# A change to a kernel

A Trainium2 kernel in raw Bass for eight cores. Each change is traced through the code before it is run; then its result is given, and at the end why.

## The inputs

From the reference program:

~~~python
D_MODEL = 1024
BATCH = 8
SEQ = 2048
DEPTH = 1
GRID_W = 64
CTX_LEN = 256
LRU_WIDTH = D_MODEL
LRU_HEADS = 8
LRU_HEAD_DIM = LRU_WIDTH // LRU_HEADS
CONV_WIDTH = 4
CONV_PAD_LEFT = 1
LRU_C = 8.0
SGU_WIDTH = D_MODEL
SGU_GROUPS = 8
SGU_GROUP_DIM = SGU_WIDTH // SGU_GROUPS
CHUNK = 128
D_MIX = LRU_WIDTH + SGU_WIDTH
D_IN = 2 * LRU_WIDTH + 3 * SGU_WIDTH
NORM_EPS = 1e-6
LN_EPS = 1e-5
def setup_inputs(seed: int = 0) -> dict:
    key = jax.random.key(seed)
    ks = jax.random.split(key, 24)
    nrm = jax.random.normal
    a_c = jax.random.uniform(ks[13], (DEPTH, 2, LRU_WIDTH), minval=0.9, maxval=0.999)
    s = a_c ** (1.0 / LRU_C)
    return {
        "x": nrm(ks[0], (BATCH, SEQ, D_MODEL)),
        "c": nrm(ks[1], (BATCH, D_MODEL)),
        "ctx": nrm(ks[2], (BATCH, CTX_LEN, D_MODEL)),
        "c_ctx": nrm(ks[3], (D_MODEL,)),
        "ada_w": nrm(ks[4], (DEPTH, D_MODEL, 3 * D_MODEL)) * (0.5 * D_MODEL ** -0.5),
        "ada_b": 0.01 * nrm(ks[5], (DEPTH, 3 * D_MODEL)),
        "norm_g": 1.0 + 0.05 * nrm(ks[6], (DEPTH, D_MODEL)),
        "w_in": nrm(ks[7], (DEPTH, D_MODEL, D_IN)) * D_MODEL ** -0.5,
        "conv_w": nrm(ks[8], (DEPTH, CONV_WIDTH, LRU_WIDTH)) * CONV_WIDTH ** -0.5,
        "conv_b": 0.01 * nrm(ks[9], (DEPTH, LRU_WIDTH)),
        "lru_wa": nrm(ks[10], (DEPTH, 2, LRU_HEADS, LRU_HEAD_DIM, LRU_HEAD_DIM)) * LRU_HEAD_DIM ** -0.5,
        "lru_ba": 0.01 * nrm(ks[11], (DEPTH, 2, LRU_HEADS, LRU_HEAD_DIM)),
        "lru_wx": nrm(ks[12], (DEPTH, 2, LRU_HEADS, LRU_HEAD_DIM, LRU_HEAD_DIM)) * LRU_HEAD_DIM ** -0.5,
        "lru_bx": 0.01 * nrm(ks[14], (DEPTH, 2, LRU_HEADS, LRU_HEAD_DIM)),
        "lru_lambda": jnp.log(s) - jnp.log1p(-s),
        "sgu_ln_g": 1.0 + 0.05 * nrm(ks[15], (DEPTH, SGU_WIDTH)),
        "sgu_ln_b": 0.01 * nrm(ks[16], (DEPTH, SGU_WIDTH)),
        "sgu_w": nrm(ks[17], (DEPTH, SGU_GROUPS, CHUNK, CHUNK)) * (0.5 * CHUNK ** -0.5),
        "sgu_b": 1.0 + 0.1 * nrm(ks[18], (DEPTH, SGU_GROUPS, CHUNK)),
        "w_out": nrm(ks[19], (DEPTH, D_MIX, D_MODEL)) * D_MIX ** -0.5,
        "final_g": 1.0 + 0.05 * nrm(ks[20], (D_MODEL,)),
    }
~~~

## The kernel

This version passes the check below. Parts that the changes do not touch are left out, as marked.

~~~python
import contextlib
import numpy as np
import concourse.bass as bass
import concourse.mybir as mybir
from concourse.bass_utils import run_bass_kernel_spmd
from concourse.alu_op_type import AluOpType as ALU
F32 = mybir.dt.float32
BF16 = mybir.dt.bfloat16
AF = mybir.ActivationFunctionType
D = 1024
T = 2048
C = 256
TT = T + C
NCORES = 8
P_CT, P_ADAB, P_NG, P_CW, P_CB, P_BA, P_BX, P_LAM, P_LNG, P_LNB = 0, 16, 40, 48, 80, 88, 104, 120, 136, 144
NPAR = 152
Q_CS, Q_MODX, Q_MODC, Q_GMX, Q_GMC, Q_E1, Q_SP, Q_CL, Q_CH, Q_HBA, Q_HBX, Q_NEGH = 0, 16, 32, 48, 56, 64, 80, 96, 112, 128, 144, 160
NDER = 168
XP = 2314
X0 = 260
XO = 259
NV = 2307
NB = 2308
NQ = 2310
def k3(t, n):
    return t.rearrange("p (k n) -> p k n", n=n)
def build_nc():
    nc = bass.Bass("TRN2", target_bir_lowering=False)
    def din(name, shape):
        return nc.dram_tensor(name, list(shape), F32, kind="ExternalInput").ap()
    x_d = din("x", [T, D])
    ctx_d = din("ctx", [C, D])
# ... lines 33 to 39 left out
    wout_d = din("w_out", [2 * D, D])
# ... lines 41 to 45 left out
    lamT_d = din("lamT", [128, 16])
# ... lines 47 to 50 left out
    out_d = nc.dram_tensor("out", [T, D], F32, kind="ExternalOutput").ap()
    winv = win_d.rearrange("(k p) n -> p k n", p=128)
    woutv = wout_d.rearrange("(k p) n -> p k n", p=128)
    adawv = adaw_d.rearrange("(k p) n -> p k n", p=128)
    wgv = wg_d.rearrange("p (q h j) -> p q h j", q=4, h=8)
    yspill_d = nc.dram_tensor("yspill", [6, 128, T], BF16).ap()
    gx_d = nc.dram_tensor("gx_sc", [128, D], F32).ap()
    with contextlib.ExitStack() as es:
        def sb(stack, name, cols, dt):
            return stack.enter_context(nc.sbuf_tensor(name, [128, cols], dt))
        def sem(name):
            return es.enter_context(nc.semaphore(name))
        par = sb(es, "par", NPAR, F32)
        der = sb(es, "der", NDER, F32)
# ... lines 65 to 67 left out
        xmT = sb(es, "xmT", 8 * XP, BF16)
        V = sb(es, "V", 8 * T, BF16)
        W16 = sb(es, "W16", 8 * 1024, BF16)
# ... lines 71 to 75 left out
        ps = es.enter_context(nc.psum_tensor("ps", [128, 4096], F32))
        with contextlib.ExitStack() as s1:
            adaW = sb(s1, "adaW", 8 * 2048, BF16)
# ... lines 79 to 92 left out
        ident = ystg[:, 0:256].bitcast(F32)
        ones_b = ystg[:, 256:384]
        csbf = ystg[:, 384:400]
        stat = ystg[:, 512:704].bitcast(F32)
        csb = ystg[:, T:T + 1024]
        junk = ystg[:, T + 1024:T + 2048]
        bgrep = sp
# ... lines 100 to 103 left out
        wol = [t[:, 0:2048].bitcast(BF16) for t in (ti0, ti1)]
# ... lines 105 to 108 left out
        d_ct, d_modpar, d_lam, d_gbias, d_conv, d_ln, d_bg, d_sb, d_fg = [sem(n) for n in (
            "d_ct", "d_modpar", "d_lam", "d_gbias", "d_conv", "d_ln", "d_bg", "d_sb", "d_fg")]
        d_xin = [sem("d_xin%d" % i) for i in range(6)]
        d_ada = [sem("d_ada%d" % i) for i in range(3)]
        d_wv, d_ws, d_rx, d_rgb, d_ru, d_rga = [sem(n) for n in ("d_wv", "d_ws", "d_rx", "d_rgb", "d_ru", "d_rga")]
        d_wg = [sem("d_wg%d" % i) for i in range(2)]
        d_wos, d_wol = sem("d_wos"), [sem("d_wol%d" % i) for i in range(2)]
        d_sp = [sem("d_sp%d" % i) for i in range(2)]
        d_yr = sem("d_yr")
        d_gxs, d_gxl = sem("d_gxs"), sem("d_gxl")
        d_xr = [sem("d_xr%d" % i) for i in range(4)]
        d_out = [sem("d_out%d" % i) for i in range(4)]
        g_idz, g_ident, g_ones, g_negh, g_pad, g_rstd, g_vrs, g_ors = [sem(n) for n in (
            "g_idz", "g_ident", "g_ones", "g_negh", "g_pad", "g_rstd", "g_vrs", "g_ors")]
        a_cs, a_e1, a_sp, a_ssq, a_xm, a_gv, a_tap, a_gb, a_u, a_ga, a_gate, a_a, a_a2, a_sq, a_osq = [sem(n) for n in (
            "a_cs", "a_e1", "a_sp", "a_ssq", "a_xm", "a_gv", "a_tap", "a_gb", "a_u", "a_ga", "a_gate", "a_a", "a_a2", "a_sq", "a_osq")]
        v_cst, v_csb, v_mod, v_gm, v_ms, v_xs, v_xm, v_gx, v_bt, v_bst, v_mv, v_ve, v_vh = [sem(n) for n in (
            "v_cst", "v_csb", "v_mod", "v_gm", "v_ms", "v_xs", "v_xm", "v_gx", "v_bt", "v_bst", "v_mv", "v_ve", "v_vh")]
        v_cv, v_xcb, v_w, v_u, v_h, v_hs, v_y, v_gg, v_mx, v_fin, v_og, v_ox, v_oms, v_of = [sem(n) for n in (
            "v_cv", "v_xcb", "v_w", "v_u", "v_h", "v_hs", "v_y", "v_gg", "v_mx", "v_fin", "v_og", "v_ox", "v_oms", "v_of")]
        p_mod, p_tr, p_v, p_gx, p_bt, p_xa, p_gb, p_u, p_ga, p_mix, p_gate, p_o = [sem(n) for n in (
            "p_mod", "p_tr", "p_v", "p_gx", "p_bt", "p_xa", "p_gb", "p_u", "p_ga", "p_mix", "p_gate", "p_o")]
        GPIECES = ((0, 1024), (1024, 2048), (2048, NV))
# ... lines 132 to 138 left out
        def role(h, j):
            return (h + j) % 4
# ... lines 141 to 154 left out
        def freed_by(kind, h, i):
            return {"v": (a_gv, h + 1), "bt": (v_bt, 8), "gx": (v_gx, 1), "xa": (v_cv, 9 * h + 3 * i + 3), "gb": (a_gb, 2 * h + i + 1),
                    "u": (a_u, 2 * h + i + 1), "ga": (a_ga, 2 * h + i + 1), "mix": (v_fin, 2 * h + i + 1), "g": (a_gate, 12 * h + i + 1)}[kind]
        def fpair(kind, h, i):
            return fat[(kind, h, i)] * 1024
        def pslice(c0, n):
            return ps[:, c0:c0 + n]
        def sync_program(e):
            e.dma_start(out=par[:, P_CT:P_CT + 16], in_=cT_d[:, :]).then_inc(d_ct, 16)
            e.dma_start(out=par[:, P_ADAB:P_ADAB + 24], in_=adabT_d[:, :]).then_inc(d_modpar, 16)
            e.dma_start(out=par[:, P_NG:P_NG + 8], in_=ngT_d[:, :]).then_inc(d_modpar, 16)
            for t in range(18):
                b6 = t % 6
                src = ctx_d[t * 128:(t + 1) * 128, :] if t < 2 else x_d[(t - 2) * 128:(t - 1) * 128, :]
                if t == 4:
                    e.wait_ge(d_ada[1], 16)
                if t >= 6:
                    e.wait_ge(v_xs, t - 5)
                e.dma_start(out=xin[:, b6 * D:(b6 + 1) * D], in_=src).then_inc(d_xin[b6], 16)
                if t == 3:
                    e.dma_start(out=par[:, P_LAM:P_LAM + 16], in_=lamT_d[:, :]).then_inc(d_lam, 16)
                    e.dma_start(out=par[:, P_BA:P_BA + 16], in_=baT_d[:, :]).then_inc(d_gbias, 16)
                    e.dma_start(out=par[:, P_BX:P_BX + 16], in_=bxT_d[:, :]).then_inc(d_gbias, 16)
                    e.dma_start(out=par[:, P_CW:P_CW + 32], in_=cwT_d[:, :]).then_inc(d_conv, 16)
                    e.dma_start(out=par[:, P_CB:P_CB + 8], in_=cbT_d[:, :]).then_inc(d_conv, 16)
                    e.dma_start(out=par[:, P_LNG:P_LNG + 8], in_=lngT_d[:, :]).then_inc(d_ln, 16)
                    e.dma_start(out=par[:, P_LNB:P_LNB + 8], in_=lnbT_d[:, :]).then_inc(d_ln, 16)
                    e.dma_start(out=sbrep, in_=sbrep_d[:, :]).then_inc(d_sb, 16)
                    e.dma_start(out=bgrep[:], in_=bgrep_d[:, :]).then_inc(d_bg, 16)
            e.wait_ge(v_gx, 1)
            e.dma_start(out=gx_d[:, :], in_=gxt).then_inc(d_gxs, 16)
            for h in range(6):
                e.wait_ge(v_y, h + 1)
                e.dma_start(out=yspill_d[h], in_=Yh[h]).then_inc(d_sp[h % 2], 16)
            e.wait_ge(d_gxs, 16)
            e.wait_ge(d_sp[0], 48)
            e.wait_ge(d_sp[1], 48)
            e.wait_ge(p_u, 16)
            for h in range(6):
                e.dma_start(out=Yfin[h], in_=yspill_d[h]).then_inc(d_yr, 16)
            e.wait_ge(v_fin, 16)
            e.wait_ge(v_u, 15)
            e.dma_start(out=gxb, in_=gx_d[:, :]).then_inc(d_gxl, 16)
            e.dma_start(out=fgb, in_=fgrep_d[:, :]).then_inc(d_fg, 16)
            for tg in range(20):
                if tg < 16:
                    if tg == 2:
                        e.wait_ge(v_h, 30)
                    if tg >= 4:
                        e.wait_ge(a_osq, tg - 3)
                    e.dma_start(out=xrb[tg % 4], in_=x_d[tg * 128:(tg + 1) * 128, :]).then_inc(d_xr[tg % 4], 16)
                if tg >= 4:
                    to = tg - 4
                    e.wait_ge(v_of, to + 1)
                    e.dma_start(out=out_d[to * 128:(to + 1) * 128, :], in_=xnb[to % 4]).then_inc(d_out[to % 4], 16)
            for i in range(4):
                e.wait_ge(d_out[i], 16 * 4)
        def load_slice(e, slot, col, sem_):
            e.dma_start(out=k3(wr[:, slot * 1024:(slot + 1) * 1024], 128), in_=winv[:, :, col:col + 128]).then_inc(sem_, 16)
        def load_wg(e, h):
            e.dma_start(out=k3(wg2[:, (h % 2) * 512:(h % 2 + 1) * 512], 128), in_=wgv[:, :, h, :]).then_inc(d_wg[h % 2], 16)
        def pool_program(e):
            for sl in range(2):
                e.dma_start(out=k3(adaW[:], 2048)[:, :, sl * 1024:(sl + 1) * 1024], in_=adawv[:, :, sl * 1024:(sl + 1) * 1024]).then_inc(d_ada[sl], 16)
            e.dma_start(out=k3(W16[:], 1024), in_=winv[:, :, 3072:4096]).then_inc(d_wv, 16)
            load_slice(e, 0, 0, d_rx)
            e.memset(ident, 0.0).then_inc(g_idz)
            e.wait_ge(g_idz, 1)
            e.affine_select(out=ident, in_=ident, pattern=[[-1, 128]], compare_op=ALU.not_equal,
                            fill=1.0, base=0, channel_multiplier=1).then_inc(g_ident)
            e.memset(ones_b, 1.0).then_inc(g_ones)
            e.memset(der[:, Q_NEGH:Q_NEGH + 1], -0.5).then_inc(g_negh)
            xm3 = k3(xmT[:], XP)
            e.memset(xm3[:, :, 0:1], 0.0).then_inc(g_pad)
            e.memset(xm3[:, :, 1 + C:X0], 0.0).then_inc(g_pad)
            e.memset(xm3[:, :, X0 + T:XP], 0.0).then_inc(g_pad)
            e.wait_ge(g_negh, 1)
            for t in range(6):
                pool_rstd(e, t)
            e.dma_start(out=wsTb[:], in_=wsT_d[:, :]).then_inc(d_ws, 16)
            load_slice(e, 1, 4096, d_rgb)
            e.wait_ge(p_mod, 1)
            e.dma_start(out=k3(adaW[:, 0:8192], 1024), in_=adawv[:, :, 2048:3072]).then_inc(d_ada[2], 16)
            for g in range(1, 9):
                if g == 3:
                    load_wg(e, 0)
                    load_wg(e, 1)
                if g == 5:
# ... lines 243 to 255 left out
            for h in range(7):
# ... lines 257 to 267 left out
                    load_slice(e, 3, 1024 + (h + 2) * 128, d_rga)
                if h == 1:
                    e.dma_start(out=k3(W16[:], 1024), in_=woutv[:, 8:16, :]).then_inc(d_wos, 16)
            e.wait_ge(v_y, 7)
            for i in range(2):
                e.dma_start(out=k3(wol[i], 1024), in_=woutv[:, 4 * i:4 * i + 4, :]).then_inc(d_wol[i], 16)
            for tg in range(16):
                so = 64 + (tg % 4) * 4
                e.wait_ge(v_oms, tg + 1)
                e.tensor_tensor(out=st3[:, so + 2:so + 3], in0=st3[:, so + 1:so + 2], in1=der[:, Q_NEGH:Q_NEGH + 1], op=ALU.pow).then_inc(g_ors)
        def pool_rstd(e, t):
            e.wait_ge(v_ms, t + 1)
            e.tensor_tensor(out=stat[:, 48 + t:49 + t], in0=stat[:, 24 + t:25 + t], in1=der[:, Q_NEGH:Q_NEGH + 1], op=ALU.pow).then_inc(g_rstd)
        def pool_vrs(e, n):
            so = (n % 4) * 16
            e.wait_ge(v_ve, n + 1)
            e.tensor_tensor(out=st3[:, so + 15:so + 16], in0=st3[:, so + 14:so + 15], in1=der[:, Q_NEGH:Q_NEGH + 1], op=ALU.pow).then_inc(g_vrs)
        def act_tap(e, h, i):
            f0 = fpair("xa", h, i)
            e.wait_ge(p_xa, 3 * h + i + 1)
            if h >= 1 and i == 0:
                e.wait_ge(v_w, 2 * h)
            e.activation(out=xc[:, 770 * i:770 * i + 770].rearrange("p (b n) -> p b n", n=385),
                         in_=pslice(f0, 1024).rearrange("p (b n) -> p b n", n=512)[:, :, 1:386], func=AF.Identity,
                         scale=par[:, P_CW + h * 4 + 1:P_CW + h * 4 + 2], bias=par[:, P_CB + h:P_CB + h + 1]).then_inc(a_tap)
        def act_v(e, n):
            e.wait_ge(p_v, n + 1)
            if n >= 4:
                e.wait_ge(v_vh, n - 3)
            e.activation(out=gv[:, (n % 4) * D:(n % 4 + 1) * D], in_=pslice(fpair("v", n, 0), 1024), func=AF.Gelu_apprx_tanh).then_inc(a_gv)
        def act_gb(e, h, i):
            e.wait_ge(p_gb, 2 * h + i + 1)
            if h == 0:
                e.wait_ge(v_bt, 8)
                e.wait_ge(d_gxs, 16)
            else:
                e.wait_ge(v_fin, 2 * (h - 1) + i + 1)
            e.activation(out=gub[:, i * 1024:(i + 1) * 1024], in_=pslice(fpair("gb", h, i), 1024), func=AF.Silu).then_inc(a_gb)
        def act_u(e, h, i):
            e.wait_ge(p_u, 2 * h + i + 1)
            if h == 0 and i == 0:
                e.wait_ge(v_gx, 1)
            else:
                e.wait_ge(v_gg, 2 * h + i)
            e.activation(out=sp[:], in_=pslice(fpair("u", h, i), 1024), func=AF.Gelu_apprx_tanh).then_inc(a_u)
        def act_ga(e, h, i):
            e.wait_ge(p_ga, 2 * h + i + 1)
            if h >= 2 and i == 0:
                e.wait_ge(d_sp[h % 2], 16 * (h // 2))
            e.activation(out=Yh[h][:, i * 1024:(i + 1) * 1024], in_=pslice(fpair("ga", h, i), 1024), func=AF.Silu).then_inc(a_ga)
        def act_gate(e, h, gate, d, q):
            s = 2 * h + d
# ... lines 320 to 328 left out
            if gate == 1 and q == 0 and h >= 2:
                e.wait_ge(v_y, h - 1)
            e.activation(out=dst[:, c0:c1], in_=pslice(fpair("g", h, j), c1 - c0), func=AF.Tanh, scale=0.5,
                         bias=der[:, hbo + col:hbo + col + 1]).then_inc(a_gate)
        def act_a(e, h, d):
            s = 2 * h + d
            tr, a = trs[d], abs_[d]
            col = d * 8 + h
            e.wait_ge(a_gate, 12 * h + 3 * d + 9)
            if h >= 1:
                e.wait_ge(v_h, 2 * s - 2)
            e.activation(out=a[:, 0:NV], in_=tr[:, 0:NV], func=AF.Exp,
                         scale=der[:, Q_CH + col:Q_CH + col + 1], bias=der[:, Q_CH + col:Q_CH + col + 1]).then_inc(a_a)
        def act_a2(e, h, d):
            s = 2 * h + d
            tr = trs[d]
            col = d * 8 + h
            e.wait_ge(a_a, s + 1)
            e.activation(out=tr[:, 0:NV], in_=tr[:, 0:NV], func=AF.Exp,
                         scale=der[:, Q_CL + col:Q_CL + col + 1], bias=der[:, Q_CL + col:Q_CL + col + 1]).then_inc(a_a2)
        def act_root(e, h, d):
            s = 2 * h + d
            tr = trs[d]
            e.wait_ge(a_a2, s + 1)
            e.activation(out=tr[:, 0:NV], in_=tr[:, 0:NV], func=AF.Sqrt, scale=-0.25, bias=0.25).then_inc(a_sq)
        def act_sq(e, t):
            b6 = t % 6
            e.wait_ge(d_xin[b6], 16 * (t // 6 + 1))
            if t >= 1:
                e.wait_ge(a_ssq, t)
            e.activation(out=junk, in_=xin[:, b6 * D:(b6 + 1) * D], func=AF.Square, accum_out=stat[:, t:t + 1]).then_inc(a_ssq)
        def act_xm(e, gi):
            gmo, sho = (Q_GMC, Q_MODC) if gi == 0 else (Q_GMX, Q_MODX)
            o0 = 1 if gi == 0 else X0 + (gi - 1) * 256
            e.wait_ge(p_tr, 2 * gi + 2)
            if gi == 0:
                e.wait_ge(v_gm, 2)
            for k in range(4):
                e.activation(out=xmT[:, k * XP + o0:k * XP + o0 + 256], in_=pslice(k * 256, 256), func=AF.Identity,
                             scale=der[:, gmo + k:gmo + k + 1], bias=der[:, sho + k:sho + k + 1]).then_inc(a_xm)
        def act_program(e):
            e.wait_ge(d_ct, 16)
            e.activation(out=csbf, in_=par[:, P_CT:P_CT + 16], func=AF.Silu).then_inc(a_cs)
            for t in range(4):
                act_sq(e, t)
            e.wait_ge(d_lam, 16)
            e.activation(out=der[:, Q_E1:Q_E1 + 16], in_=par[:, P_LAM:P_LAM + 16], func=AF.Exp, scale=-1.0).then_inc(a_e1)
            e.wait_ge(a_e1, 1)
            e.activation(out=der[:, Q_SP:Q_SP + 16], in_=der[:, Q_E1:Q_E1 + 16], func=AF.Ln, bias=1.0, scale=1.0).then_inc(a_sp)
            act_xm(e, 0)
            for g in range(9):
                if g >= 2:
                    act_v(e, 2 * g - 3)
                if g == 5:
# ... lines 383 to 388 left out
                    act_sq(e, 2 * g + 5)
                if g <= 7:
                    act_xm(e, g + 1)
                if g >= 1:
                    act_v(e, 2 * g - 2)
            act_v(e, 15)
            act_tap(e, 0, 2)
            e.wait_ge(p_gx, 1)
            e.wait_ge(v_cst, 4)
            e.wait_ge(v_vh, 16)
            e.wait_ge(p_tr, 18)
            for h in range(8):
                act_ga(e, h, 0)
# ... lines 402 to 434 left out
            for tg in range(16):
                so = 64 + (tg % 4) * 4
                e.wait_ge(v_ox, tg + 1)
                e.activation(out=xrb[tg % 4], in_=xnb[tg % 4], func=AF.Square, accum_out=st3[:, so:so + 1]).then_inc(a_osq)
        def dve_conv(e, h, i):
            xcp = xc[:, 770 * i:770 * i + 770].rearrange("p (b n) -> p b n", n=385)
            src = pslice(fpair("xa", h, i), 1024).rearrange("p (b n) -> p b n", n=512)
            e.wait_ge(a_tap, 3 * h + i + 1)
            for j, tp in enumerate((0, 2, 3)):
                if j > 0:
                    e.wait_ge(v_cv, 9 * h + 3 * i + j)
                e.scalar_tensor_tensor(out=xcp, in0=src[:, :, tp:tp + 385], scalar=par[:, P_CW + h * 4 + tp:P_CW + h * 4 + tp + 1], in1=xcp,
                                       op0=ALU.mult, op1=ALU.add).then_inc(v_cv)
        def dve_cast(e, h):
            e.wait_ge(v_cv, 9 * h + 9)
            if h >= 1:
                e.wait_ge(p_gate, 12 * h)
            e.tensor_copy(out=xcb[:, 0:NV], in_=xc[:, 0:NV]).then_inc(v_xcb)
        def dve_w(e, s):
            ti = tis[s % 4]
            e.wait_ge(a_gate, 12 * (s // 2) + 3 + 3 * (s % 2))
            e.wait_ge(v_cv, 9 * (s // 2) + 9)
            e.scalar_tensor_tensor(out=ti[:, 0:NV], in0=ti[:, 0:NV], scalar=1.0, in1=xc[:, 0:NV], op0=ALU.add, op1=ALU.mult).then_inc(v_w)
        def dve_u(e, s):
            ti = tis[s % 4]
            e.wait_ge(v_w, s + 1)
            e.wait_ge(a_sq, s + 1)
            e.tensor_tensor(out=ti[:, 0:NV], in0=ti[:, 0:NV], in1=trs[s % 2][:, 0:NV], op=ALU.mult).then_inc(v_u)
# ... lines 463 to 476 left out
        def dve_sum(e, h, c0=0, c1=T):
            s = 2 * h + 1
            e.wait_ge(v_h, 2 * s + 2)
            e.tensor_tensor(out=tis[s % 4][:, XO + c0:XO + c1], in0=tis[(s - 1) % 4][:, XO + c0:XO + c1],
                            in1=tis[s % 4][:, XO + c0:XO + c1], op=ALU.add).then_inc(v_hs)
        def dve_y(e, h, c0=0, c1=T):
            s = 2 * h + 1
            e.wait_ge(v_hs, h + 1 + c0 // 1024)
            e.wait_ge(a_ga, 2 * h + 2)
            e.tensor_tensor(out=Yh[h][:, c0:c1], in0=tis[s % 4][:, XO + c0:XO + c1], in1=Yh[h][:, c0:c1], op=ALU.mult).then_inc(v_y)
        def dve_gg(e, h, i):
            e.wait_ge(a_u, 2 * h + i + 1)
            e.wait_ge(a_gb, 2 * h + i + 1)
            e.tensor_tensor(out=gub[:, i * 1024:(i + 1) * 1024], in0=gub[:, i * 1024:(i + 1) * 1024], in1=sp[:], op=ALU.mult).then_inc(v_gg)
        def dve_mix(e, h, i):
            f = pslice(fpair("mix", h, i), 1024).rearrange("p (n c) -> p n c", c=128)
            e.wait_ge(p_mix, 2 * h + i + 1)
            e.scalar_tensor_tensor(out=f, in0=f, scalar=par[:, P_LNG + h:P_LNG + h + 1],
                                   in1=Bt[:, h * 128:(h + 1) * 128].unsqueeze(1).to_broadcast([128, 8, 128]), op0=ALU.mult, op1=ALU.add).then_inc(v_mx)
        def dve_fin(e, h, i):
            f = pslice(fpair("mix", h, i), 1024)
            e.wait_ge(v_mx, 2 * h + i + 1)
            e.wait_ge(v_gg, 2 * h + i + 1)
            e.tensor_tensor(out=V[:, h * T + i * 1024:h * T + (i + 1) * 1024], in0=f, in1=gub[:, i * 1024:(i + 1) * 1024], op=ALU.mult).then_inc(v_fin)
        def dve_bn(e, n):
            so = (n % 4) * 16
            g = gv[:, (n % 4) * D:(n % 4 + 1) * D]
            e.wait_ge(a_gv, n + 1)
            for hf in range(2):
                e.bn_stats(out=st3[:, so + hf * 6:so + hf * 6 + 6], in_=g[:, hf * 512:(hf + 1) * 512]).then_inc(v_bst)
            e.wait_ge(v_bst, 2 * n + 2)
            e.bn_aggr(out=st3[:, so + 12:so + 14], in_=st3[:, so:so + 12]).then_inc(v_mv)
            e.wait_ge(v_mv, n + 1)
            e.tensor_scalar(out=st3[:, so + 14:so + 15], in0=st3[:, so + 13:so + 14], scalar1=1e-5, scalar2=None, op0=ALU.add).then_inc(v_ve)
        def dve_vhat(e, n):
            so = (n % 4) * 16
            g = gv[:, (n % 4) * D:(n % 4 + 1) * D]
            e.wait_ge(g_vrs, n + 1)
            e.tensor_scalar(out=k3(V[:], T)[:, :, n * 128:(n + 1) * 128], in0=k3(g, 128), scalar1=st3[:, so + 12:so + 13],
                            scalar2=st3[:, so + 15:so + 16], op0=ALU.subtract, op1=ALU.mult).then_inc(v_vh)
        def dve_ms(e, t):
            e.wait_ge(a_ssq, t + 1)
            e.tensor_scalar(out=stat[:, 24 + t:25 + t], in0=stat[:, t:t + 1], scalar1=1.0 / D, scalar2=1e-6, op0=ALU.mult, op1=ALU.add).then_inc(v_ms)
        def dve_xs(e, t):
            b6, b3 = t % 6, t % 3
            e.wait_ge(g_rstd, t + 1)
            if t >= 3:
                e.wait_ge(p_tr, t - 2)
            e.tensor_scalar(out=xs[:, b3 * D:(b3 + 1) * D], in0=xin[:, b6 * D:(b6 + 1) * D], scalar1=stat[:, 48 + t:49 + t], scalar2=None, op0=ALU.mult).then_inc(v_xs)
        def dve_xm(e, gi):
            gmo, sho = (Q_GMC, Q_MODC) if gi == 0 else (Q_GMX, Q_MODX)
            o0 = 1 if gi == 0 else X0 + (gi - 1) * 256
            e.wait_ge(p_tr, 2 * gi + 2)
            for k in range(4, 8):
                e.tensor_scalar(out=xmT[:, k * XP + o0:k * XP + o0 + 256], in0=pslice(k * 256, 256), scalar1=der[:, gmo + k:gmo + k + 1],
                                scalar2=der[:, sho + k:sho + k + 1], op0=ALU.mult, op1=ALU.add).then_inc(v_xm)
        def dve_bt(e):
            e.wait_ge(p_bt, 1)
            e.wait_ge(d_sb, 16)
            e.wait_ge(d_ln, 32)
            fb = fpair("bt", 0, 0)
            for g in range(8):
                e.scalar_tensor_tensor(
                    out=Bt[:, g * 128:(g + 1) * 128], in0=pslice(fb + g * 128, 128),
                    scalar=par[:, P_LNB + g:P_LNB + g + 1], in1=sbrep[:, g * 128:(g + 1) * 128], op0=ALU.mult, op1=ALU.add).then_inc(v_bt)
        def dve_program(e):
            e.wait_ge(g_ones, 1)
            e.wait_ge(a_cs, 1)
            for k in range(8):
                e.tensor_scalar(out=csb[:, k * 128:(k + 1) * 128], in0=ones_b, scalar1=csbf[:, 2 * k:2 * k + 1],
                                scalar2=None, op0=ALU.mult).then_inc(v_csb)
            modps = ps[:, 7 * 512:7 * 512 + 32].rearrange("p (f v) -> p f v", v=2)
            for t in range(4):
                dve_ms(e, t)
                dve_xs(e, t)
            e.wait_ge(a_sp, 1)
            e.tensor_scalar(out=der[:, Q_CL:Q_CL + 16], in0=der[:, Q_SP:Q_SP + 16], scalar1=-8.0, scalar2=None, op0=ALU.mult).then_inc(v_cst)
            e.tensor_scalar(out=der[:, Q_CH:Q_CH + 16], in0=der[:, Q_SP:Q_SP + 16], scalar1=-4.0, scalar2=None, op0=ALU.mult).then_inc(v_cst)
            e.wait_ge(d_gbias, 32)
            e.tensor_scalar(out=der[:, Q_HBA:Q_HBA + 16], in0=par[:, P_BA:P_BA + 16], scalar1=0.5, scalar2=None, op0=ALU.mult).then_inc(v_cst)
            e.tensor_scalar(out=der[:, Q_HBX:Q_HBX + 16], in0=par[:, P_BX:P_BX + 16], scalar1=0.5, scalar2=None, op0=ALU.mult).then_inc(v_cst)
            e.wait_ge(p_mod, 1)
            e.wait_ge(d_modpar, 32)
            e.tensor_tensor(out=der[:, Q_MODX:Q_MODX + 16], in0=modps[:, :, 0], in1=par[:, P_ADAB:P_ADAB + 16], op=ALU.add).then_inc(v_mod)
            e.tensor_tensor(out=der[:, Q_MODC:Q_MODC + 16], in0=modps[:, :, 1], in1=par[:, P_ADAB:P_ADAB + 16], op=ALU.add).then_inc(v_mod)
            e.wait_ge(v_mod, 2)
            e.scalar_tensor_tensor(out=der[:, Q_GMX:Q_GMX + 8], in0=der[:, Q_MODX + 8:Q_MODX + 16], scalar=1.0, in1=par[:, P_NG:P_NG + 8],
                                   op0=ALU.add, op1=ALU.mult).then_inc(v_gm)
            e.scalar_tensor_tensor(out=der[:, Q_GMC:Q_GMC + 8], in0=der[:, Q_MODC + 8:Q_MODC + 16], scalar=1.0, in1=par[:, P_NG:P_NG + 8],
                                   op0=ALU.add, op1=ALU.mult).then_inc(v_gm)
            e.wait_ge(v_gm, 2)
            dve_xm(e, 0)
            for g in range(9):
                if g >= 2:
                    dve_bn(e, 2 * g - 3)
                    dve_vhat(e, 2 * g - 4)
                if g == 4:
                    dve_bt(e)
                if g == 5:
                    e.wait_ge(d_conv, 32)
# ... lines 577 to 601 left out
            for h in range(8):
# ... lines 603 to 609 left out
                    dve_y(e, h - 1)
                dve_w(e, s)
                if h < 7:
                    dve_gg(e, h, 0)
                    dve_w(e, s + 1)
                    dve_mix(e, h, 0)
                    dve_fin(e, h, 0)
                    dve_gg(e, h, 1)
# ... lines 618 to 639 left out
            for tg in range(17):
                if tg < 16:
                    xn_ = xnb[tg % 4]
                    e.wait_ge(p_o, tg + 1)
                    if tg >= 4:
                        e.wait_ge(d_out[tg % 4], 16 * (tg // 4))
                    e.tensor_tensor(out=xn_, in0=pslice(opair(tg), 1024), in1=gxb, op=ALU.mult).then_inc(v_og)
                    e.wait_ge(v_og, tg + 1)
                    e.wait_ge(d_xr[tg % 4], 16 * (tg // 4 + 1))
                    e.tensor_tensor(out=xn_, in0=xn_, in1=xrb[tg % 4], op=ALU.add).then_inc(v_ox)
                if tg >= 1:
# ... lines 651 to 653 left out
                    e.wait_ge(a_osq, to + 1)
                    e.tensor_scalar(out=st3[:, so + 1:so + 2], in0=st3[:, so:so + 1], scalar1=1.0 / D, scalar2=1e-6, op0=ALU.mult, op1=ALU.add).then_inc(v_oms)
                    e.wait_ge(g_ors, to + 1)
                    e.scalar_tensor_tensor(out=xo_, in0=xo_, scalar=st3[:, so + 2:so + 3], in1=fgb, op0=ALU.mult, op1=ALU.mult).then_inc(v_of)
        def pe_free(e, kind, h, i):
            f = former[(kind, h, i)]
            if f is not None:
                if f[0] == "t":
                    e.wait_ge(a_xm, 36)
                    e.wait_ge(v_xm, 36)
                else:
                    freed, count = freed_by(*f)
                    e.wait_ge(freed, count)
            return fpair(kind, h, i)
        def pe_v(e, n):
            c = pe_free(e, "v", n, 0)
            gi = 1 + n // 2
            e.wait_ge(a_xm, 4 * gi + 4)
            e.wait_ge(v_xm, 4 * gi + 4)
            o = X0 + n * 128
            for hf in range(2):
                for k in range(8):
                    i = e.matmul(pslice(c + hf * 512, 512), lhsT=xmT[:, k * XP + o:k * XP + o + 128],
                                 rhs=W16[:, k * 1024 + hf * 512:k * 1024 + (hf + 1) * 512], start=(k == 0), stop=(k == 7))
            i.then_inc(p_v)
        def pe_xa(e, h, i):
            c = pe_free(e, "xa", h, i)
            e.wait_ge(d_rx, 16 * (h + 1))
            for b in range(2):
                o = 385 * (2 * i + b)
                for k in range(8):
                    m = e.matmul(pslice(c + b * 512, 388), lhsT=wr[:, k * 128:(k + 1) * 128], rhs=xmT[:, k * XP + o:k * XP + o + 388],
                                 start=(k == 0), stop=(k == 7))
            m.then_inc(p_xa)
        def pe_half(e, kind, h, i, b, slot, landed):
            if b == 0:
                pe_free(e, kind, h, i)
                e.wait_ge(landed, 16 * (h + 1))
            c = fpair(kind, h, i)
            o = X0 + i * 1024 + b * 512
            for k in range(8):
                m = e.matmul(pslice(c + b * 512, 512), lhsT=wr[:, slot * 1024 + k * 128:slot * 1024 + (k + 1) * 128],
                             rhs=xmT[:, k * XP + o:k * XP + o + 512], start=(k == 0), stop=(k == 7))
            return m
        def pe_u(e, h, i):
            pe_half(e, "u", h, i, 0, 2, d_ru)
            pe_half(e, "u", h, i, 1, 2, d_ru).then_inc(p_u)
        def pe_ga(e, h, i):
            pe_half(e, "ga", h, i, 0, 3, d_rga)
            pe_half(e, "ga", h, i, 1, 3, d_rga).then_inc(p_ga)
        def pe_mix(e, h, i):
            c = pe_free(e, "mix", h, i)
            for n in range(8):
                o = h * T + (8 * i + n) * 128
                m = e.matmul(pslice(c + n * 128, 128), lhsT=V[:, o:o + 128], rhs=wsTb[:, h * 128:(h + 1) * 128],
                             start=True, stop=True, skip_group_check=True)
            m.then_inc(p_mix)
        def pe_gate(e, h, j):
            gate, d, q = 1 - j // 6, j // 3 % 2, j % 3
            c0, c1 = GPIECES[q]
            if j == 0:
                e.wait_ge(v_xcb, h + 1)
                e.wait_ge(d_wg[h % 2], 16 * (h // 2 + 1))
            c = pe_free(e, "g", h, j)
            wo = (h % 2) * 512 + (gate * 2 + d) * 128
            for q0 in range(c0, c1, 512):
                q1 = min(q0 + 512, c1)
                m = e.matmul(pslice(c + q0 - c0, q1 - q0), lhsT=wg2[:, wo:wo + 128], rhs=xcb[:, q0:q1], start=True, stop=True)
            m.then_inc(p_gate)
        def opair(tg):
            return role(7, (2 + tg) % 4) * 1024
        def pe_out(e, tg, kcs, first, last):
# ... lines 726 to 735 left out
            return m
        def pe_tr(e, gi):
            for t in (2 * gi, 2 * gi + 1):
                b3, tt = t % 3, t % 2
                e.wait_ge(v_xs, t + 1)
                if tt == 0 and gi >= 1:
                    e.wait_ge(a_xm, 4 * gi)
                    e.wait_ge(v_xm, 4 * gi)
                for k in range(8):
                    c0 = k * 256 + tt * 128
                    i = e.transpose(out=pslice(c0, 128), in_=xs[:, b3 * D + k * 128:b3 * D + (k + 1) * 128], identity=ident)
                i.then_inc(p_tr)
        def pe_program(e):
            e.wait_ge(g_ident, 1)
            pe_tr(e, 0)
            e.wait_ge(a_cs, 1)
            for fc in range(16):
                if fc % 8 == 0:
                    e.wait_ge(d_ada[fc // 8], 16)
                for k in range(8):
                    i = e.matmul(ps[:, 7 * 512 + fc * 2:7 * 512 + fc * 2 + 2], lhsT=adaW[:, k * 2048 + fc * 128:k * 2048 + (fc + 1) * 128],
                                 rhs=csbf[:, 2 * k:2 * k + 2], start=(k == 0), stop=(k == 7), skip_group_check=True)
            i.then_inc(p_mod)
            pe_tr(e, 1)
            e.wait_ge(d_wv, 16)
            e.wait_ge(v_mod, 2)
            for g in range(1, 9):
                if g <= 7:
                    pe_tr(e, g + 1)
                pe_v(e, 2 * g - 2)
                pe_v(e, 2 * g - 1)
                if g == 3:
                    c = pe_free(e, "bt", 0, 0)
                    e.wait_ge(d_ws, 16)
                    e.wait_ge(g_ones, 1)
                    for hf in range(2):
# ... lines 772 to 777 left out
                    pe_xa(e, 0, 1)
            pe_xa(e, 0, 2)
            c = pe_free(e, "gx", 0, 0)
            e.wait_ge(d_ada[2], 16)
            e.wait_ge(v_csb, 8)
            for hf in range(2):
                for k in range(8):
# ... lines 785 to 790 left out
            for h in range(8):
# ... lines 792 to 795 left out
                pe_gate(e, h, 3)
                pe_half(e, "gb", h, 0, 1, 1, d_rgb).then_inc(p_gb)
                pe_gate(e, h, 4)
                pe_gate(e, h, 5)
                pe_half(e, "gb", h, 1, 0, 1, d_rgb)
                pe_gate(e, h, 6)
                pe_gate(e, h, 7)
                pe_half(e, "gb", h, 1, 1, 1, d_rgb).then_inc(p_gb)
                for j in range(8, 12):
                    pe_gate(e, h, j)
# ... lines 806 to 848 left out
_NC_CACHE = {}
# ... lines 850 to 854 left out
    def colT(v, nchunk):
        return f(np.asarray(v, dtype=np.float32).reshape(nchunk, 128).T)
# ... lines 857 to 886 left out
~~~

## The check

Each version is built for the chip and then run in the instruction-level simulator with its race detector on. The run must end, and the outputs must be finite and agree with the reference within bounds. A version can fail by a data race, a semaphore race, a deadlock, NaN or inf, wrong values, a read of memory that it has not written, or a refusal by the build. The simulator fills memory that was never written with NaN and refuses most reads of bytes that still belong to an earlier tile. The race detector takes semaphore waits and drains, with what follows from them, as order. Queue order serves between TensorE's matmuls and transposes, except in the row-tile case below; on another engine it does not order a compute instruction's write after an earlier compute instruction's read, whatever the distance. It also counts as data races, when nothing orders them, two engines on one PSUM bank and 32-partition quadrant, reads included; two matmuls from different row tiles of one tiling mode into one bank and quadrant; and two Pool instructions in which different Q7 cores both read or both write the same 16 partitions, the cores being counted from each operand's start partition. A wait on an engine's compute instruction covers its earlier compute instructions. Most reads of SBUF or PSUM bytes last written under another tensor's name are refused, padding included.

## Change 1, to the kernel above

~~~diff
--- before.py
+++ after.py
@@ -55,6 +55,8 @@
     wgv = wg_d.rearrange("p (q h j) -> p q h j", q=4, h=8)
     yspill_d = nc.dram_tensor("yspill", [6, 128, T], BF16).ap()
     gx_d = nc.dram_tensor("gx_sc", [128, D], F32).ap()
+    wol_d = nc.dram_tensor("wol_sc", [D, D], BF16).ap()
+    wolv = wol_d.rearrange("(k p) n -> p k n", p=128)
     with contextlib.ExitStack() as es:
         def sb(stack, name, cols, dt):
             return stack.enter_context(nc.sbuf_tensor(name, [128, cols], dt))
@@ -93,6 +95,9 @@
         ident = ystg[:, 0:256].bitcast(F32)
         ones_b = ystg[:, 256:384]
         csbf = ystg[:, 384:400]
+        adaf = [adaW[:, :].bitcast(F32), V[:, :].bitcast(F32)]
+        adab = xmT[:, 0:16384]
+        wvf = adaW[:, :].bitcast(F32)
         stat = ystg[:, 512:704].bitcast(F32)
         csb = ystg[:, T:T + 1024]
         junk = ystg[:, T + 1024:T + 2048]
@@ -109,9 +114,12 @@
         d_ct, d_modpar, d_lam, d_gbias, d_conv, d_ln, d_bg, d_sb, d_fg = [sem(n) for n in (
             "d_ct", "d_modpar", "d_lam", "d_gbias", "d_conv", "d_ln", "d_bg", "d_sb", "d_fg")]
         d_xin = [sem("d_xin%d" % i) for i in range(6)]
-        d_ada = [sem("d_ada%d" % i) for i in range(3)]
-        d_wv, d_ws, d_rx, d_rgb, d_ru, d_rga = [sem(n) for n in ("d_wv", "d_ws", "d_rx", "d_rgb", "d_ru", "d_rga")]
+        d_ada = [sem("d_ada%d" % i) for i in range(9)]
+        d_ws, d_rx, d_rgb, d_ru, d_rga = [sem(n) for n in ("d_ws", "d_rx", "d_rgb", "d_ru", "d_rga")]
+        d_wv = [sem("d_wv%d" % i) for i in range(4)]
+        v_ac, v_wc, a_wc = sem("v_ac"), sem("v_wc"), sem("a_wc")
         d_wg = [sem("d_wg%d" % i) for i in range(2)]
+        d_woc = sem("d_woc")
         d_wos, d_wol = sem("d_wos"), [sem("d_wol%d" % i) for i in range(2)]
         d_sp = [sem("d_sp%d" % i) for i in range(2)]
         d_yr = sem("d_yr")
@@ -157,28 +165,48 @@
                     "u": (a_u, 2 * h + i + 1), "ga": (a_ga, 2 * h + i + 1), "mix": (v_fin, 2 * h + i + 1), "g": (a_gate, 12 * h + i + 1)}[kind]
         def fpair(kind, h, i):
             return fat[(kind, h, i)] * 1024
+        def group_at(p):
+            return p + 1 if p < 2 else 0 if p == 2 else p
+        def place_of(gi):
+            return gi - 1 if gi <= 2 else gi
         def pslice(c0, n):
             return ps[:, c0:c0 + n]
+        def load_ada(e, sl, c):
+            e.dma_start(out=k3(adaf[sl], 1024)[:, 2 * c:2 * c + 2, :],
+                        in_=adawv[:, 2 * c:2 * c + 2, sl * 1024:(sl + 1) * 1024]).then_inc(d_ada[4 * sl + c], 16)
+        def load_wv(e, c):
+            e.dma_start(out=k3(wvf, 1024)[:, 2 * c:2 * c + 2, :], in_=winv[:, 2 * c:2 * c + 2, 3072:4096]).then_inc(d_wv[c], 16)
         def sync_program(e):
             e.dma_start(out=par[:, P_CT:P_CT + 16], in_=cT_d[:, :]).then_inc(d_ct, 16)
             e.dma_start(out=par[:, P_ADAB:P_ADAB + 24], in_=adabT_d[:, :]).then_inc(d_modpar, 16)
             e.dma_start(out=par[:, P_NG:P_NG + 8], in_=ngT_d[:, :]).then_inc(d_modpar, 16)
+            e.dma_start(out=par[:, P_LAM:P_LAM + 16], in_=lamT_d[:, :]).then_inc(d_lam, 16)
             for t in range(18):
+                if t == 0:
+                    for c in range(4):
+                        load_ada(e, 0, c)
+                    load_ada(e, 1, 0)
+                    load_ada(e, 1, 1)
+                if t == 2:
+                    load_ada(e, 1, 2)
+                    load_ada(e, 1, 3)
+                    e.wait_ge(v_ac, 4)
+                    for c in range(4):
+                        load_wv(e, c)
                 b6 = t % 6
-                src = ctx_d[t * 128:(t + 1) * 128, :] if t < 2 else x_d[(t - 2) * 128:(t - 1) * 128, :]
-                if t == 4:
-                    e.wait_ge(d_ada[1], 16)
+                gi = group_at(t // 2)
+                src = ctx_d[(t % 2) * 128:(t % 2 + 1) * 128, :] if gi == 0 else x_d[(2 * gi - 2 + t % 2) * 128:(2 * gi - 1 + t % 2) * 128, :]
                 if t >= 6:
                     e.wait_ge(v_xs, t - 5)
                 e.dma_start(out=xin[:, b6 * D:(b6 + 1) * D], in_=src).then_inc(d_xin[b6], 16)
-                if t == 3:
-                    e.dma_start(out=par[:, P_LAM:P_LAM + 16], in_=lamT_d[:, :]).then_inc(d_lam, 16)
+                if t == 5:
                     e.dma_start(out=par[:, P_BA:P_BA + 16], in_=baT_d[:, :]).then_inc(d_gbias, 16)
                     e.dma_start(out=par[:, P_BX:P_BX + 16], in_=bxT_d[:, :]).then_inc(d_gbias, 16)
                     e.dma_start(out=par[:, P_CW:P_CW + 32], in_=cwT_d[:, :]).then_inc(d_conv, 16)
                     e.dma_start(out=par[:, P_CB:P_CB + 8], in_=cbT_d[:, :]).then_inc(d_conv, 16)
                     e.dma_start(out=par[:, P_LNG:P_LNG + 8], in_=lngT_d[:, :]).then_inc(d_ln, 16)
                     e.dma_start(out=par[:, P_LNB:P_LNB + 8], in_=lnbT_d[:, :]).then_inc(d_ln, 16)
+                if t == 7:
                     e.dma_start(out=sbrep, in_=sbrep_d[:, :]).then_inc(d_sb, 16)
                     e.dma_start(out=bgrep[:], in_=bgrep_d[:, :]).then_inc(d_bg, 16)
             e.wait_ge(v_gx, 1)
@@ -189,6 +217,10 @@
             e.wait_ge(d_gxs, 16)
             e.wait_ge(d_sp[0], 48)
             e.wait_ge(d_sp[1], 48)
+            e.wait_ge(d_woc, 16)
+            e.wait_ge(v_y, 7)
+            for i in range(2):
+                e.dma_start(out=k3(wol[i], 1024), in_=wolv[:, 4 * i:4 * i + 4, :]).then_inc(d_wol[i], 16)
             e.wait_ge(p_u, 16)
             for h in range(6):
                 e.dma_start(out=Yfin[h], in_=yspill_d[h]).then_inc(d_yr, 16)
@@ -214,28 +246,30 @@
         def load_wg(e, h):
             e.dma_start(out=k3(wg2[:, (h % 2) * 512:(h % 2 + 1) * 512], 128), in_=wgv[:, :, h, :]).then_inc(d_wg[h % 2], 16)
         def pool_program(e):
-            for sl in range(2):
-                e.dma_start(out=k3(adaW[:], 2048)[:, :, sl * 1024:(sl + 1) * 1024], in_=adawv[:, :, sl * 1024:(sl + 1) * 1024]).then_inc(d_ada[sl], 16)
-            e.dma_start(out=k3(W16[:], 1024), in_=winv[:, :, 3072:4096]).then_inc(d_wv, 16)
-            load_slice(e, 0, 0, d_rx)
             e.memset(ident, 0.0).then_inc(g_idz)
             e.wait_ge(g_idz, 1)
             e.affine_select(out=ident, in_=ident, pattern=[[-1, 128]], compare_op=ALU.not_equal,
                             fill=1.0, base=0, channel_multiplier=1).then_inc(g_ident)
             e.memset(ones_b, 1.0).then_inc(g_ones)
             e.memset(der[:, Q_NEGH:Q_NEGH + 1], -0.5).then_inc(g_negh)
+            e.wait_ge(g_negh, 1)
+            for t in range(2):
+                pool_rstd(e, t)
+            e.wait_ge(p_mod, 1)
             xm3 = k3(xmT[:], XP)
             e.memset(xm3[:, :, 0:1], 0.0).then_inc(g_pad)
             e.memset(xm3[:, :, 1 + C:X0], 0.0).then_inc(g_pad)
             e.memset(xm3[:, :, X0 + T:XP], 0.0).then_inc(g_pad)
-            e.wait_ge(g_negh, 1)
-            for t in range(6):
+            for t in range(2, 6):
                 pool_rstd(e, t)
             e.dma_start(out=wsTb[:], in_=wsT_d[:, :]).then_inc(d_ws, 16)
-            load_slice(e, 1, 4096, d_rgb)
-            e.wait_ge(p_mod, 1)
-            e.dma_start(out=k3(adaW[:, 0:8192], 1024), in_=adawv[:, :, 2048:3072]).then_inc(d_ada[2], 16)
+            load_slice(e, 0, 0, d_rx)
+            load_slice(e, 1, 2048, d_ru)
             for g in range(1, 9):
+                if g == 2:
+                    e.wait_ge(v_wc, 2)
+                    e.wait_ge(a_wc, 2)
+                    e.dma_start(out=k3(adaW[:, 0:8192], 1024), in_=adawv[:, :, 2048:3072]).then_inc(d_ada[8], 16)
                 if g == 3:
                     load_wg(e, 0)
                     load_wg(e, 1)
@@ -268,9 +302,8 @@
                     load_slice(e, 3, 1024 + (h + 2) * 128, d_rga)
                 if h == 1:
                     e.dma_start(out=k3(W16[:], 1024), in_=woutv[:, 8:16, :]).then_inc(d_wos, 16)
-            e.wait_ge(v_y, 7)
-            for i in range(2):
-                e.dma_start(out=k3(wol[i], 1024), in_=woutv[:, 4 * i:4 * i + 4, :]).then_inc(d_wol[i], 16)
+                if h == 3:
+                    e.dma_start(out=wol_d[:, :], in_=wout_d[0:D, :]).then_inc(d_woc, 16)
             for tg in range(16):
                 so = 64 + (tg % 4) * 4
                 e.wait_ge(v_oms, tg + 1)
@@ -357,11 +390,15 @@
             if t >= 1:
                 e.wait_ge(a_ssq, t)
             e.activation(out=junk, in_=xin[:, b6 * D:(b6 + 1) * D], func=AF.Square, accum_out=stat[:, t:t + 1]).then_inc(a_ssq)
-        def act_xm(e, gi):
+        def act_wc(e, c):
+            e.wait_ge(d_wv[c], 16)
+            e.activation(out=W16[:, c * 2048:(c + 1) * 2048], in_=wvf[:, c * 2048:(c + 1) * 2048], func=AF.Copy).then_inc(a_wc)
+        def act_xm(e, p):
+            gi = group_at(p)
             gmo, sho = (Q_GMC, Q_MODC) if gi == 0 else (Q_GMX, Q_MODX)
             o0 = 1 if gi == 0 else X0 + (gi - 1) * 256
-            e.wait_ge(p_tr, 2 * gi + 2)
-            if gi == 0:
+            e.wait_ge(p_tr, 2 * p + 2)
+            if p == 0:
                 e.wait_ge(v_gm, 2)
             for k in range(4):
                 e.activation(out=xmT[:, k * XP + o0:k * XP + o0 + 256], in_=pslice(k * 256, 256), func=AF.Identity,
@@ -369,14 +406,22 @@
         def act_program(e):
             e.wait_ge(d_ct, 16)
             e.activation(out=csbf, in_=par[:, P_CT:P_CT + 16], func=AF.Silu).then_inc(a_cs)
-            for t in range(4):
-                act_sq(e, t)
             e.wait_ge(d_lam, 16)
             e.activation(out=der[:, Q_E1:Q_E1 + 16], in_=par[:, P_LAM:P_LAM + 16], func=AF.Exp, scale=-1.0).then_inc(a_e1)
             e.wait_ge(a_e1, 1)
             e.activation(out=der[:, Q_SP:Q_SP + 16], in_=der[:, Q_E1:Q_E1 + 16], func=AF.Ln, bias=1.0, scale=1.0).then_inc(a_sp)
+            for t in range(2):
+                act_sq(e, t)
             act_xm(e, 0)
-            for g in range(9):
+            act_wc(e, 1)
+            act_wc(e, 3)
+            act_sq(e, 2)
+            act_sq(e, 3)
+            act_v(e, 0)
+            act_sq(e, 4)
+            act_sq(e, 5)
+            act_xm(e, 1)
+            for g in range(1, 9):
                 if g >= 2:
                     act_v(e, 2 * g - 3)
                 if g == 5:
@@ -389,7 +434,7 @@
                     act_sq(e, 2 * g + 5)
                 if g <= 7:
                     act_xm(e, g + 1)
-                if g >= 1:
+                if g >= 2:
                     act_v(e, 2 * g - 2)
             act_v(e, 15)
             act_tap(e, 0, 2)
@@ -523,10 +568,18 @@
             if t >= 3:
                 e.wait_ge(p_tr, t - 2)
             e.tensor_scalar(out=xs[:, b3 * D:(b3 + 1) * D], in0=xin[:, b6 * D:(b6 + 1) * D], scalar1=stat[:, 48 + t:49 + t], scalar2=None, op0=ALU.mult).then_inc(v_xs)
-        def dve_xm(e, gi):
+        def dve_ac(e, c):
+            e.wait_ge(d_ada[c], 16)
+            sl, k = c // 4, 2 * (c % 4)
+            e.tensor_copy(out=k3(adab, 2048)[:, k:k + 2, sl * 1024:(sl + 1) * 1024], in_=k3(adaf[sl], 1024)[:, k:k + 2, :]).then_inc(v_ac)
+        def dve_wc(e, c):
+            e.wait_ge(d_wv[c], 16)
+            e.tensor_copy(out=W16[:, c * 2048:(c + 1) * 2048], in_=wvf[:, c * 2048:(c + 1) * 2048]).then_inc(v_wc)
+        def dve_xm(e, p):
+            gi = group_at(p)
             gmo, sho = (Q_GMC, Q_MODC) if gi == 0 else (Q_GMX, Q_MODX)
             o0 = 1 if gi == 0 else X0 + (gi - 1) * 256
-            e.wait_ge(p_tr, 2 * gi + 2)
+            e.wait_ge(p_tr, 2 * p + 2)
             for k in range(4, 8):
                 e.tensor_scalar(out=xmT[:, k * XP + o0:k * XP + o0 + 256], in0=pslice(k * 256, 256), scalar1=der[:, gmo + k:gmo + k + 1],
                                 scalar2=der[:, sho + k:sho + k + 1], op0=ALU.mult, op1=ALU.add).then_inc(v_xm)
@@ -546,15 +599,12 @@
                 e.tensor_scalar(out=csb[:, k * 128:(k + 1) * 128], in0=ones_b, scalar1=csbf[:, 2 * k:2 * k + 1],
                                 scalar2=None, op0=ALU.mult).then_inc(v_csb)
             modps = ps[:, 7 * 512:7 * 512 + 32].rearrange("p (f v) -> p f v", v=2)
-            for t in range(4):
-                dve_ms(e, t)
-                dve_xs(e, t)
-            e.wait_ge(a_sp, 1)
-            e.tensor_scalar(out=der[:, Q_CL:Q_CL + 16], in0=der[:, Q_SP:Q_SP + 16], scalar1=-8.0, scalar2=None, op0=ALU.mult).then_inc(v_cst)
-            e.tensor_scalar(out=der[:, Q_CH:Q_CH + 16], in0=der[:, Q_SP:Q_SP + 16], scalar1=-4.0, scalar2=None, op0=ALU.mult).then_inc(v_cst)
-            e.wait_ge(d_gbias, 32)
-            e.tensor_scalar(out=der[:, Q_HBA:Q_HBA + 16], in0=par[:, P_BA:P_BA + 16], scalar1=0.5, scalar2=None, op0=ALU.mult).then_inc(v_cst)
-            e.tensor_scalar(out=der[:, Q_HBX:Q_HBX + 16], in0=par[:, P_BX:P_BX + 16], scalar1=0.5, scalar2=None, op0=ALU.mult).then_inc(v_cst)
+            for c in range(8):
+                dve_ac(e, c)
+                if c == 6:
+                    for t in range(2):
+                        dve_ms(e, t)
+                        dve_xs(e, t)
             e.wait_ge(p_mod, 1)
             e.wait_ge(d_modpar, 32)
             e.tensor_tensor(out=der[:, Q_MODX:Q_MODX + 16], in0=modps[:, :, 0], in1=par[:, P_ADAB:P_ADAB + 16], op=ALU.add).then_inc(v_mod)
@@ -566,10 +616,22 @@
                                    op0=ALU.add, op1=ALU.mult).then_inc(v_gm)
             e.wait_ge(v_gm, 2)
             dve_xm(e, 0)
+            for c in (0, 2):
+                dve_wc(e, c)
+            for t in range(2, 4):
+                dve_ms(e, t)
+                dve_xs(e, t)
             for g in range(9):
                 if g >= 2:
                     dve_bn(e, 2 * g - 3)
                     dve_vhat(e, 2 * g - 4)
+                if g == 2:
+                    e.wait_ge(a_sp, 1)
+                    e.tensor_scalar(out=der[:, Q_CL:Q_CL + 16], in0=der[:, Q_SP:Q_SP + 16], scalar1=-8.0, scalar2=None, op0=ALU.mult).then_inc(v_cst)
+                    e.tensor_scalar(out=der[:, Q_CH:Q_CH + 16], in0=der[:, Q_SP:Q_SP + 16], scalar1=-4.0, scalar2=None, op0=ALU.mult).then_inc(v_cst)
+                    e.wait_ge(d_gbias, 32)
+                    e.tensor_scalar(out=der[:, Q_HBA:Q_HBA + 16], in0=par[:, P_BA:P_BA + 16], scalar1=0.5, scalar2=None, op0=ALU.mult).then_inc(v_cst)
+                    e.tensor_scalar(out=der[:, Q_HBX:Q_HBX + 16], in0=par[:, P_BX:P_BX + 16], scalar1=0.5, scalar2=None, op0=ALU.mult).then_inc(v_cst)
                 if g == 4:
                     dve_bt(e)
                 if g == 5:
@@ -610,8 +672,8 @@
                     dve_y(e, h - 1)
                 dve_w(e, s)
                 if h < 7:
+                    dve_w(e, s + 1)
                     dve_gg(e, h, 0)
-                    dve_w(e, s + 1)
                     dve_mix(e, h, 0)
                     dve_fin(e, h, 0)
                     dve_gg(e, h, 1)
@@ -667,12 +729,14 @@
             return fpair(kind, h, i)
         def pe_v(e, n):
             c = pe_free(e, "v", n, 0)
-            gi = 1 + n // 2
-            e.wait_ge(a_xm, 4 * gi + 4)
-            e.wait_ge(v_xm, 4 * gi + 4)
+            p = place_of(1 + n // 2)
+            e.wait_ge(a_xm, 4 * p + 4)
+            e.wait_ge(v_xm, 4 * p + 4)
             o = X0 + n * 128
             for hf in range(2):
                 for k in range(8):
+                    if n == 0 and hf == 0 and k % 2 == 0:
+                        e.wait_ge((v_wc, a_wc)[k // 2 % 2], k // 4 + 1)
                     i = e.matmul(pslice(c + hf * 512, 512), lhsT=xmT[:, k * XP + o:k * XP + o + 128],
                                  rhs=W16[:, k * 1024 + hf * 512:k * 1024 + (hf + 1) * 512], start=(k == 0), stop=(k == 7))
             i.then_inc(p_v)
@@ -746,24 +810,27 @@
                     i = e.transpose(out=pslice(c0, 128), in_=xs[:, b3 * D + k * 128:b3 * D + (k + 1) * 128], identity=ident)
                 i.then_inc(p_tr)
         def pe_program(e):
+            e.wait_ge(a_cs, 1)
             e.wait_ge(g_ident, 1)
-            pe_tr(e, 0)
-            e.wait_ge(a_cs, 1)
-            for fc in range(16):
-                if fc % 8 == 0:
-                    e.wait_ge(d_ada[fc // 8], 16)
-                for k in range(8):
-                    i = e.matmul(ps[:, 7 * 512 + fc * 2:7 * 512 + fc * 2 + 2], lhsT=adaW[:, k * 2048 + fc * 128:k * 2048 + (fc + 1) * 128],
-                                 rhs=csbf[:, 2 * k:2 * k + 2], start=(k == 0), stop=(k == 7), skip_group_check=True)
+            for c in range(8):
+                if c == 7:
+                    pe_tr(e, 0)
+                e.wait_ge(v_ac, c + 1)
+                for fc in range(c // 4 * 8, c // 4 * 8 + 8):
+                    for k in (2 * (c % 4), 2 * (c % 4) + 1):
+                        i = e.matmul(ps[:, 7 * 512 + fc * 2:7 * 512 + fc * 2 + 2], lhsT=adab[:, k * 2048 + fc * 128:k * 2048 + (fc + 1) * 128],
+                                     rhs=csbf[:, 2 * k:2 * k + 2], start=(c == 0 and fc == 0 and k == 0), stop=(k == 7), skip_group_check=True)
             i.then_inc(p_mod)
-            pe_tr(e, 1)
-            e.wait_ge(d_wv, 16)
             e.wait_ge(v_mod, 2)
             for g in range(1, 9):
-                if g <= 7:
+                if 2 <= g <= 7:
                     pe_tr(e, g + 1)
                 pe_v(e, 2 * g - 2)
+                if g == 1:
+                    pe_tr(e, 1)
                 pe_v(e, 2 * g - 1)
+                if g == 1:
+                    pe_tr(e, 2)
                 if g == 3:
                     c = pe_free(e, "bt", 0, 0)
                     e.wait_ge(d_ws, 16)
@@ -778,7 +845,7 @@
                     pe_xa(e, 0, 1)
             pe_xa(e, 0, 2)
             c = pe_free(e, "gx", 0, 0)
-            e.wait_ge(d_ada[2], 16)
+            e.wait_ge(d_ada[8], 16)
             e.wait_ge(v_csb, 8)
             for hf in range(2):
                 for k in range(8):
~~~

### Trace

1. Hunks in order.
   - New DRAM `wol_sc`, BF16 [1024, 1024].
   - Views `adaf` (F32 over `adaW` and `V`), `adab` (over `xmT`), `wvf` (over `adaW`).
   - Semaphores: nine `d_ada`, four `d_wv`, new `v_ac`, `v_wc`, `a_wc`, `d_woc`.
   - `group_at`/`place_of` reorder the row groups as 1, 2, 0, 3 to 8.
   - sync: `lam` load moves up, `ada` and `wv` load in F32 pieces, the `t == 4` wait goes, and `wol` loads come from `wol_sc`.
   - pool: `ada`/`wv` loads go, pad memsets move behind `p_mod`, `d_rx` moves, `load_slice(e, 1, 4096, d_rgb)` becomes `load_slice(e, 1, 2048, d_ru)`, the third `ada` part moves to `g == 2`, `wol_sc` is filled at `h == 3`.
   - ACT and DVE: casts `act_wc`, `dve_ac`, `dve_wc`; squares, constants and `dve_w` move.
   - PE: modulation runs by k pairs with one `start`; `pe_v(0)` waits per W16 piece; transposes move.

2. Sizes and types of the views. `adaW` and `V` each hold 16384 BF16 columns, so 8192 F32 columns. `load_ada` writes `k3(adaf[sl], 1024)[:, 2c:2c+2, :]`, the last trip covering columns 6144 to 8191. These sync DMAs move F32 to F32, so nothing casts. The Trainium skill's DMA page ties casts to GpSimd; the remaining casting DMAs are all in `pool_program`. The reload of `wol` by sync is BF16 to BF16. The views keep their tensors' own names.

3. Is `adaW` overwritten too early? Sync issues `load_wv` after `e.wait_ge(v_ac, 4)`, and `dve_ac` trips 0 to 3 are exactly the readers of `adaf[0]`. Pool overwrites `adaW[:, 0:8192]` after `v_wc` 2 and `a_wc` 2, which cover all four readers of `wvf`. Both overwrites have a wait in front.

4. Is `adab` still being read when `xmT` is written? The last reader is the c=7 matmul with `i.then_inc(p_mod)`. Pool memsets follow `e.wait_ge(p_mod, 1)`. DVE waits on `p_mod` before `v_mod` and `v_gm`, and its `dve_xm(e, 0)` follows. ACT waits for `v_gm` 2, a later consequence. The pad writes precede `pool_rstd` of t=2, so anything ordered behind `g_rstd` 3 sees them.

5. `V` is read by `dve_ac` 4 to 7 and first written after those reads by `dve_vhat`. Queue order alone would not serve on DVE, but `dve_vhat` waits on `g_vrs`, whose Pool producer waited on `v_ve`, a later DVE instruction than those reads. That closes it.

6. Modulation accumulation. Only c=0, fc=0, k=0 has `start`; its M is 128, so it clears bank 7 in all four quadrants. At c=0, fc=1, k=0 the columns 2 and 3 have clear bits and are overwritten; k=1 then adds. At c=4, fc=8 starts on columns 16 and 17, still clear. The last addition for each fc is k=7. `pe_tr(e, 0)` at c=7 writes columns 0 to 2047, banks 0 to 3, so the sums stay intact. This matches the skill's PSUM idiom of a single `first_mm` with disjoint columns. DVE reads `modps` after `p_mod`, and PE waits `v_mod` 2 before it goes on.

7. Startup waits. Sync at t=2 needs `v_ac` 4, fed by `ada` pieces it has already issued. DVE after c=6 needs `g_rstd` 1 and 2; ACT squares 0 and 1 and Pool's first two rstd calls come before anything of theirs that waits on modulation. PE then runs `pe_tr(0)` and finishes `p_mod`. No cycle appears.

8. `pe_v(0)` waits: k=0 `v_wc` 1 (piece 0), k=2 `a_wc` 1 (piece 1), k=4 `v_wc` 2 (piece 2), k=6 `a_wc` 2 (piece 3). DVE runs pieces 0, 2 and ACT runs 1, 3, so the counts name the right pieces. `act_v(e, 0)` needs this tile before `act_sq` 4; `pe_tr(1)` needs `v_xs` 4, supplied by DVE's t=2, 3 calls from ACT squares 2, 3, ahead of `act_v(0)`.

9. Group order. Position 0 is group 1, 1 is group 2, 2 is group 0. `place_of(1)`=0, `place_of(2)`=1, `place_of(3)`=3; the sync source and the `act_xm`/`dve_xm` destinations use the same map. At p=2 the source is `ctx` rows 0 to 255 and `o0` is 1. PE transposes run 0, 1, 2, then 3 to 8. The middle lines of the ACT and DVE g loops are left out, so their trip details are not claimed.

10. Slice loads: who now fills slot 1 for `gb`, and who raises `d_rgb`? The removed line is `load_slice(e, 1, 4096, d_rgb)`, raising `d_rgb` by 16. The new line fills slot 1 from column 2048 and raises `d_ru`. The consumers are unchanged: `pe_half(e, "gb", h, 1, 0, 1, d_rgb)` uses slot 1 and executes `e.wait_ge(landed, 16 * (h + 1))`; `pe_u` uses slot 2 with `d_ru`. No other diff line adds a `d_rgb` increment.

11. Could a left-out load make up for it? Those Pool lines are the same before and after. Slot 1 holds a single head's `gb` weights and must be replaced once per head. For h=0 the need is 16, for h=3 it is 64, for h=7 it is 128: eight loads. Before the change, one was the removed line and seven refills fit `for h in range(7)`. After it, seven give 112, and the h=7 wait for 128 is never met. Earlier still, a refill for head 1 has to follow head 0's use of slot 1, hence `p_gb`, while PE at h=0 waits for `d_rgb` 16 before it can raise `p_gb`. The refill's own waits are left out, but the missing sixteenth count per head holds anyway.

12. The extra `d_ru` count could also let `pe_u` pass before slot 2 has landed, a possible race or ambiguous wait. The printed h=0 `gb` calls stand in the gate sequence, and `act_gb` plus `dve_gg` need their results; the position of `pe_u` relative to them is left out. In the likely order PE halts at `gb` first.

13. The `wol` path: Pool fills `wol_sc` at `h == 3`, sync waits `d_woc` 16 and `v_y` 7 before reading and writing. That is ordered, but Pool may never reach it. Swapping `dve_w(e, s + 1)` ahead of `dve_gg` needs gate trips that do not depend on `gg` in the printed lines.

14. Weighing. The staging through `adaW`, `V` and `xmT` is covered by waits. The certain fault is the lost `d_rgb` increment: PE waits on a count that no producer can supply, at head 0 if refills wait for use, at head 7 at the latest. The extra `d_ru` increment is a second fault. The forecast is a hang.

Verdict before the run: it deadlocks (chance of passing: 4 in 100).

### Result

The version deadlocked.

~~~text
DeadlockException: Deadlock detected!
simulate(): machine quiescent with 5 timeline(s) still parked — deadlock:
  Core 0: PE waits for PL, PL waits for PE.
  Core 0: PE is stuck at I-2852 (EventSemaphore, just before kernel.py:759): d_rgb (Sem126) is 0 and must be >= 16. PL I-2003 (DMACopy, kernel.py:245) would add 16, but comes 1 instruction after I-2002, where PL is stuck; 6 more instructions would add to it.
  Core 0: PL is stuck at I-2002 (EventSemaphore, just before kernel.py:245): p_gb (Sem211) is 0 and must be >= 2. PE I-2873 (Matmult, kernel.py:759) would add 1, but comes 21 instructions after I-2852, where PE is stuck; 15 more instructions would add to it.
  Core 0: ACT is stuck at I-372 (EventSemaphore, just before kernel.py:364): p_gate (Sem215) is 2 and must be >= 3. PE I-2862 (Matmult, kernel.py:785) would add 1, but comes 10 instructions after I-2852, where PE is stuck; 93 more instructions would add to it.
  Core 0: DVE is stuck at I-1268 (EventSemaphore, just before kernel.py:502): a_gate (Sem173) is 2 and must be >= 3. ACT I-373 (Activation, kernel.py:364) would add 1, but comes 1 instruction after I-372, where ACT is stuck; 93 more instructions would add to it.
  Core 0: SP is stuck at I-103 (EventSemaphore, just before kernel.py:216): v_y (Sem197) is 0 and must be >= 1. DVE I-1329 (TensorTensor, kernel.py:531) would add 1, but comes 61 instructions after I-1268, where DVE is stuck; 8 more instructions would add to it.
~~~

## Trying a fix

Steps 10 and 11 found it. PE's `d_rgb` 0 against 16 is head 0's wait; PL's I-2003 and 6 more are seven loads for eight heads, parked behind `p_gb`. Restoring column 4096 and `d_rgb` also removes the surplus `d_ru` of step 12.

~~~diff
--- before.py
+++ after.py
@@ -265,5 +265,5 @@
             e.dma_start(out=wsTb[:], in_=wsT_d[:, :]).then_inc(d_ws, 16)
             load_slice(e, 0, 0, d_rx)
-            load_slice(e, 1, 2048, d_ru)
+            load_slice(e, 1, 4096, d_rgb)
             for g in range(1, 9):
                 if g == 2:
~~~

PE's head 0 wait gets its 16 from a load with no wait on PE's later work, slot 1 holds the weights that `gb` multiplies, and eight loads reach 128. `d_ru` returns to its earlier total. The remaining risk lies behind the old halt: `dve_w(e, s + 1)` now precedes `dve_gg`, and `wol` travels through `wol_sc`. Both look ordered in the printed lines, though left-out ACT lines could still close a cycle, so a pass is likely. Chance of passing: 88 in 100.

The patched version passed the check.

The run confirms that the one restored line removes the hang and that the `dve_w` order and the `wol_sc` path behind the old halt pass in the simulator; the patched version was not run on a chip. The patch cures the fault: the weights in slot 1 and the count of `d_rgb` both return. It takes back one line of the change and adds no wait. The other hunks were not tested alone.

## Why change 1 failed

A wait for a count can be met only if enough increments come from instructions that do not themselves need what the waiting engine does after that wait. A producer may depend on the waiting engine's earlier work: the restored load stands behind Pool's `e.wait_ge(p_mod, 1)`, which PE supplies before it comes to head 0's wait. The rule follows from the semaphore waits in the code. Before the change, the load from column 4096 raised `d_rgb` ahead of the Pool loop over `g`, so head 0 had its weights before any refill had to wait for the use of slot 1.

By the code's semaphore arithmetic a chip would hang too, since no other engine raises `d_rgb`; not run. The Trainium skill's page on debugging hangs lists unsatisfiable semaphore waits as a cause of hangs.

The trace in hindsight. The forecast before the run was right, and steps 10 and 11 decided it. Step 11's inference that a refill must wait for `p_gb` rested on left-out Pool lines; the message settles it.

Step 12's second fault, the extra `d_ru` increment, was left open; the patched version does not have it, since the repaired line raises `d_rgb`. PE does halt at "gb" of head 0, as guessed there; the message does not say whether a `pe_u` had run before it.

Step 13's doubt about the `dve_w` swap is settled for the simulator: the swap stays in the patched version, which passed. Its doubt whether Pool reaches `h == 3` is settled as no in the failing run.

Step 11's "missing sixteenth count per head" is loosely put: one load, sixteen counts, is missing in all, which leaves every head's wait sixteen short.

To carry over. When an increment is taken from a semaphore, as by a load that is given another one, count the increments left against each wait on it, and check whether a producer that a wait needs itself waits on something that the consumer does only after that wait.
